# A change to a kernel

A Trainium2 kernel in Tile for eight cores. Each change is traced through the code before it is run; then its result is given, and at the end why.

## The inputs

From the reference program:

~~~python
D_MODEL = 2048
BATCH = 1
SEQ = 256
DEPTH = 1
GRID_W = 64
CTX_LEN = 256
MLA_HEADS = 8
Q_LORA = 512
KV_LORA = 256
NOPE_DIM = 128
ROPE_DIM = 64
V_DIM = 128
QK_DIM = NOPE_DIM + ROPE_DIM
ROPE_THETA = 10000.0
Q_BLOCK = 128
CHUNK = 128
SGU_GROUPS = 8
SGU_WIDTH = 1024
SGU_GROUP_DIM = SGU_WIDTH // SGU_GROUPS
D_FF = ((8 * D_MODEL // 3 + 255) // 256) * 256
N_BRANCH = 2
N_MOD = 6
EPS = 1e-6
OFF_KVC = Q_LORA
OFF_U = OFF_KVC + KV_LORA + ROPE_DIM
OFF_V = OFF_U + SGU_WIDTH
OFF_GATE = OFF_V + SGU_WIDTH
IN_COLS = OFF_GATE + N_BRANCH * D_MODEL
kernel_name = "hybrid_mla_sgu_prefix_dit_block"
_first_inputs = setup_float32
_narrow_inputs = setup_float32
~~~

The reference program's inputs, by name, type and shape, before any split over the cores:

~~~text
x: bfloat16 [1, 256, 2048]
c: bfloat16 [1, 2048]
ctx: bfloat16 [1, 256, 2048]
c_ctx: bfloat16 [2048]
w_mod: bfloat16 [1, 2048, 12288]
b_mod: bfloat16 [1, 12288]
norm1_g: bfloat16 [1, 2048]
w_in: bfloat16 [1, 2048, 6976]
q_norm_g: bfloat16 [1, 512]
kv_norm_g: bfloat16 [1, 256]
w_uq: bfloat16 [1, 512, 1536]
w_ukv: bfloat16 [1, 256, 2048]
qk_norm_q: bfloat16 [1, 192]
qk_norm_k: bfloat16 [1, 192]
sgu_norm_g: bfloat16 [1, 1024]
sgu_norm_b: bfloat16 [1, 1024]
w_spatial: bfloat16 [1, 8, 128, 128]
b_spatial: bfloat16 [1, 8, 128]
w_br_attn: bfloat16 [1, 1024, 2048]
w_br_sgu: bfloat16 [1, 1024, 2048]
w_out: bfloat16 [1, 2048, 2048]
norm2_g: bfloat16 [1, 2048]
w_ffn_in: bfloat16 [1, 2048, 11264]
w_ffn_out: bfloat16 [1, 5632, 2048]
~~~

## The kernel

This version passes the check below. Parts that the changes do not touch are left out, as marked.

~~~python
import contextlib
import ml_dtypes
import numpy as np
from concourse import bass, mybir
F32 = mybir.dt.float32
BF = mybir.dt.bfloat16
ALU = mybir.AluOpType
AF = mybir.ActivationFunctionType
AX = mybir.AxisListType
G8 = [list(range(8))]
EPS = 1e-6
WINDOW = 1100 * 1024
ALL = ("core_a", "core_b", "hbm")
def input_shard_spec():
    return {
        "x": (None, None, ALL),
        "ctx": (None, None, ALL),
        "w_uq": (None, None, ALL),
        "w_ukv": (None, None, ALL),
        "w_spatial": (None, ALL, None, None),
        "b_spatial": (None, ALL, None),
        "sgu_norm_g": (None, ALL),
# ... lines 23 to 55 left out
def kernel(tc, ins, outs):
    nc = tc.nc
    out = outs[0]
    V, S, P, PE = nc.vector, nc.scalar, nc.gpsimd, nc.tensor
# ... lines 60 to 62 left out
    with contextlib.ExitStack() as es:
# ... lines 64 to 69 left out
        def sb(name, shape, dt=BF):
            return pool.tile(shape, dt, name=name)
        def wt(name, shape, offset):
            return wp.tile(shape, BF, name=name, offset=offset)
        cnt = [0]
        def tmp(shape, dt=BF):
            cnt[0] += 1
            return tp.tile(shape, dt, name=f"tmp{cnt[0]}", tag="tmp")
        def mmt(shape, dt=F32):
            cnt[0] += 1
            return pm.tile(shape, dt, name=f"mm{cnt[0]}", tag="mm")
        def smt(shape, dt=F32):
            cnt[0] += 1
            return ps.tile(shape, dt, name=f"sm{cnt[0]}", tag="sm")
        loads = []
        def load(dst, src, nbytes=131072, after=None):
            ins = nc.sync.dma_start(out=dst, in_=src)
            total = nbytes
            dep = mybir.DependencyInfo(mybir.DependencyClass.Sync, mybir.DependencyReason.DATA)
            for name, n in reversed(loads):
                total += n
                if total > WINDOW:
                    tc.add_manual_dep(ins.ins, name, dep, reason="load window")
                    break
            if after is not None:
                tc.add_manual_dep(ins.ins, after.ins.name, dep, reason="behind the exchange")
            loads.append((ins.ins.name, nbytes))
        warm_in = sb("warm_in", [128, 512])
        V.memset(warm_in[:], 0.0)
        def warm(n):
            pw_ = smt([128, 512])
            for _ in range(n):
                PE.matmul(pw_[:], lhsT=warm_in[:, 0:128], rhs=warm_in[:], start=True, stop=True)
        RA, RB, RC, RD = 0, 16384, 45056, 69632
        ss_all = sb("ss_all", [128, 8, 4], F32)
        lrecv = sb("lrecv", [128, 8, 288])
        lat_all = sb("lat_all", [128, 8, 288])
        hx_all = sb("hx_all", [128, 8, 512])
        vs_all = sb("vs_all", [128, 8, 4], F32)
        oT_all = sb("oT_all", [128, 8, 256])
        sT_all = sb("sT_all", [128, 8, 256])
        m_all = sb("m_all", [128, 2, 8, 256])
        y_all = sb("y_all", [128, 2, 8, 260])
        y2_all = sb("y2_all", [128, 2, 8, 1], F32)
        fr = m_all
        fin = hx_all
        vecs = sb("vecs", [25, 128])
        P.memset(vecs[:], 0.0)
        wm_v = ins["w_mod"][0].rearrange("(p j) (i n) -> p j i n", j=16, i=6)
        cT = sb("cT", [128, 2, 16])
# ... lines 120 to 126 left out
        S.dma_start(out=xs[:], in_=ins["x"][0].rearrange("(t p) f -> p t f", p=128))
        S.dma_start(out=cs[:], in_=ins["ctx"][0].rearrange("(t p) f -> p t f", p=128))
        S.dma_start(out=cT[:, 0, :], in_=ins["c"][0].rearrange("(p j) -> p j", p=128))
        S.dma_start(out=cT[:, 1, :], in_=ins["c_ctx"].rearrange("(p j) -> p j", p=128))
        P.dma_start(out=const[:], in_=const_d[:, :])
        for r0, n, w, src in (
            (0, 2, 128, ins["norm1_g"][0].rearrange("(r n) -> r n", n=128)),
            (2, 2, 128, ins["norm2_g"][0].rearrange("(r n) -> r n", n=128)),
# ... lines 135 to 139 left out
        ):
            P.dma_start(out=vecs[r0:r0 + n, 0:w], in_=src)
        wm1 = wt("wm1", [128, 16, 2, 256], RA)
        j0 = 0
        for nj in (4, 4, 4, 2, 2):
            for i in range(2):
# ... lines 146 to 155 left out
        win_v = ins["w_in"][0].rearrange("(j p) n -> p j n", p=128)
        def load_win(c0, n, base, step, jn, after=None, qs=(0, 1, 2, 3)):
            for q in qs:
                load(win[:, q * jn:(q + 1) * jn, c0:c0 + n],
                     win_v[:, q * jn:(q + 1) * jn, bass.ds(pid * step + base, n)], 262144, after)
# ... lines 161 to 171 left out
        ones = sb("ones", [128, 128])
# ... lines 173 to 176 left out
        V.memset(mhalf[:], -0.5)
        def rsqrt_small(dst, src, n):
            P.tensor_tensor(dst, src, mhalf[:, 0:n], op=ALU.pow)
        with tc.collective(
            replica_groups=G8, sems=18,
            shared_outs=[t[:] for t in (ss_all, lrecv, lat_all, hx_all, vs_all, oT_all, sT_all, m_all, y_all, y2_all)],
        ) as cc:
            sems = list(cc.sems)
            def allgather(dst, src, pattern="R p f -> S p R f"):
                sem = sems.pop(0)
                inc = cc.remote_dma_broadcast_einops(dst, src, remote_sem=sem, repeat=pattern)
                trig = cc.last_trigger
                cc.wait_inc(sem, inc, acquire=[dst])
                return trig
            def alltoall(dst, src):
                sem = sems.pop(0)
                inc = cc.remote_dma_broadcast_einops(dst, src, remote_sem=sem, rearrange="R p S f -> S p R f")
                cc.wait_inc(sem, inc, acquire=[dst])
            ss = sb("ss", [128, 4], F32)
            for t in range(2):
# ... lines 197 to 199 left out
            th = sb("th", [128, 2, 16], F32)
# ... lines 201 to 208 left out
            vec = sb("vec", [128, 25], F32)
# ... lines 210 to 225 left out
            pmod = smt([128, 4, 2])
            def mod_part1(js):
                for j in js:
                    for i in range(2):
                        for b in range(2):
                            PE.matmul(pmod[:, 2 * i + b, :], lhsT=wm1[:, j, i, 128 * b:128 * b + 128], rhs=sc[:, j, :],
                                      start=(j == 0 and i == 0 and b == 0), stop=(j == 15), skip_group_check=True)
# ... lines 233 to 319 left out
            V.tensor_copy(lat[:], pls[:])
            trig = allgather(lat_all[:], lat[:])
            load_win(0, 128, 832, 128, 4, trig, (2, 3))
            load(wsp[:], ins["w_spatial"][0, 0], 65536)
            load(bsp[:], ins["b_spatial"][0], 1024)
            load(gsg[:, 0, :], ins["sgu_norm_g"][0:1, :].broadcast_to([128, 128]), 65536)
            load(gsg[:, 1, :], ins["sgu_norm_b"][0:1, :].broadcast_to([128, 128]), 65536)
            load_win(256, 256, 2880, 256, 4)
            load_win(512, 256, 4928, 256, 4)
            def slot(s, n=1):
                return lat_all[:, :, 32 * s:32 * (s + n)].rearrange("p R (s i) -> p s R i", i=32)
            def hchunk(k):
                return hx_all[:, k // 2, 256 * (k % 2):256 * (k % 2) + 256]
            warm(5)
            vg = sb("vg", [128, 2, 128], F32)
            vst = sb("vst", [128, 4], F32)
            for t in range(2):
                pvv = mmt([128, 128])
                for k in range(16):
                    PE.matmul(pvv[:], lhsT=hchunk(k)[:, 128 * t:128 * t + 128], rhs=win[:, k, 128:256],
                              start=(k == 0), stop=(k == 15))
                S.activation(vg[:, t, :], pvv[:], AF.Gelu, accum_out=vst[:, t:t + 1])
            for t in range(2):
                S.activation(tmp([128, 128])[:], vg[:, t, :], AF.Square, accum_out=vst[:, 2 + t:3 + t])
            allgather(vs_all[:], vst[:])
            wba = wt("wba", [128, 8, 256], RC + 16384)
            wbs = wt("wbs", [128, 8, 256], RC + 20480)
            wo = wt("wo", [128, 16, 256], RD)
            wm20 = wt("wm20", [128, 16, 2, 256], RA)
            blocks = {2: wm20[:, :, 0, :], 4: wm20[:, :, 1, :], 3: wt("wm23", [128, 16, 256], RC)[:],
                      5: sb("wm25", [128, 16, 256])[:]}
            def load_mod(i, after=None):
                for q in range(4):
                    load(blocks[i][:, 4 * q:4 * q + 4, :], wm_v[:, 4 * q:4 * q + 4, i, bass.ds(pid * 256, 256)], 262144,
                         after)
            def load_rows(w, nm, nj):
                for q in range(nj // 4):
                    load(w[:, 4 * q:4 * q + 4, :],
                         ins[nm][0].rearrange("(j p) n -> p j n", p=128)[:, 4 * q:4 * q + 4, :], 262144)
            load_rows(wba, "w_br_attn", 8)
            load_rows(wbs, "w_br_sgu", 8)
            load_mod(2)
            load_mod(4)
            load_rows(wo, "w_out", 16)
            gt = sb("gt", [128, 4, 256])
            def gate(b):
                pg = mmt([128, 256])
                for k in range(16):
                    PE.matmul(pg[:], lhsT=win[:, k, 256 + 128 * b:384 + 128 * b], rhs=hchunk(k),
                              start=(k == 0), stop=(k == 15))
                return lambda: S.activation(gt[:, b, :], pg[:], AF.Tanh, scale=0.5)
            def u_part():
                pu = mmt([128, 256])
                for k in range(16):
                    PE.matmul(pu[:], lhsT=win[:, k, 0:128], rhs=hchunk(k), start=(k == 0), stop=(k == 15))
                ug = sb("ug", [128, 256], F32)
                S.activation(ug[:], pu[:], AF.Gelu)
                return ug
            m2 = sb("m2", [128, 8], F32)
            def mod2(i):
                pm2 = smt([128, 2])
                for j in range(16):
                    for b in range(2):
                        PE.matmul(pm2[:, b:b + 1], lhsT=blocks[i][:, j, 128 * b:128 * b + 128],
                                  rhs=sc[:, j, 0:1], start=(j == 0 and b == 0), stop=(j == 15), skip_group_check=True)
                V.tensor_tensor(m2[:, 2 * i - 4:2 * i - 2], pm2[:], vec[:, 13 + 2 * i:15 + 2 * i], op=ALU.add)
            kvl = sb("kvl", [128, 4, 256])
            krl = sb("krl", [128, 256])
            skv = tmp([128, 5, 256])
            sqc = tmp([128, 4, 256])
            V.tensor_copy(kvl[:].rearrange("p s (R i) -> p s R i", i=32), slot(4, 4))
            V.tensor_copy(krl[:].rearrange("p (R i) -> p R i", i=32), slot(8)[:, 0])
            V.tensor_tensor(skv[:, 4, :], krl[:], krl[:], op=ALU.mult)
            V.tensor_tensor(skv[:, 0:4, :], kvl[:], kvl[:], op=ALU.mult)
            pqn = mmt([128, 256])
            pqr = mmt([128, 256])
            for j in range(4):
                PE.matmul(pqn[:], lhsT=wq[:, j, 0:128], rhs=slot(j)[:, 0], start=(j == 0), stop=(j == 3))
            pkv = [mmt([128, 2, 256]) for _ in range(2)]
            for t in range(4):
                for j in range(2):
                    PE.matmul(pkv[t // 2][:, t % 2, :], lhsT=kvl[:, 2 * (t // 2) + j, 128 * (t % 2):128 * (t % 2) + 128],
                              rhs=wkv[:, j, :], start=(t % 2 == 0 and j == 0), stop=(j == 1), skip_group_check=True)
            pst = smt([128, 2, 4])
            for t in range(4):
                c = slice(128 * (t % 2), 128 * (t % 2) + 128)
                PE.matmul(pst[:, 1, t:t + 1], lhsT=skv[:, 4, c], rhs=const[:, 384 + t // 2:385 + t // 2],
                          start=(t == 0), stop=True, skip_group_check=True)
                for j in range(2):
                    PE.matmul(pst[:, 0, t:t + 1], lhsT=skv[:, 2 * (t // 2) + j, c], rhs=ones[:, 0:1],
                              start=False, stop=(j == 1), skip_group_check=True)
            for j in range(4):
                PE.matmul(pqr[:], lhsT=wq[:, j, 128:256], rhs=slot(j)[:, 0], start=(j == 0), stop=(j == 3))
            pkr = mmt([128, 4, 128])
            for t in range(4):
                g = t // 2
                PE.matmul(pkr[:, t, :], lhsT=krl[:, 128 * (t % 2):128 * (t % 2) + 128],
                          rhs=const[:, 128 + 128 * g:256 + 128 * g], start=(t == 0), stop=True, skip_group_check=True)
            s1 = sb("s1", [128, 4], F32)
            for t in range(4):
# ... lines 420 to 496 left out
            for t in range(2):
                c = slice(128 * t, 128 * t + 128)
                sc_ = mmt([128, 512])
                PE.matmul(sc_[:], lhsT=qn[:, c], rhs=kn[:], start=True, stop=False)
                PE.matmul(sc_[:], lhsT=qr[:, c], rhs=kr[:], start=False, stop=True)
                psc.append(sc_)
            pw = smt([128, 128], BF)
            PE.transpose(pw[:], wsp[:], ident)
            gate_done = [gate(0)]
# ... lines 506 to 509 left out
            dg = [sb(f"dg{t}", [128, 128]) for t in range(2)]
            pr = [tmp([128, 512]) for t in range(2)]
            for t in range(2):
                V.reduce_max(mx[t][:], psc[t][:], axis=AX.X)
                V.scalar_tensor_tensor(nb[t][:], mx[t][:], -1.0, rq[:, t:t + 1], op0=ALU.mult, op1=ALU.mult)
                S.activation(pr[t][:], psc[t][:], AF.Exp, scale=rq[:, t:t + 1], bias=nb[t][:, 0:1],
                             accum_out=sm[t][:, 0:1])
            vs = sb("vs", [128, 4], F32)
            V.reduce_sum(vs[:], vs_all[:].rearrange("p r f -> p f r"), axis=AX.X)
            mu = sb("mu", [128, 2], F32)
            V.tensor_scalar_mul(mu[:], vs[:, 0:2], 1.0 / 1024)
            var = sb("var", [128, 2], F32)
            mu2 = sb("mu2", [128, 2], F32)
            V.tensor_tensor(mu2[:], mu[:], mu[:], op=ALU.mult)
            V.scalar_tensor_tensor(var[:], vs[:, 2:4], 1.0 / 1024, mu2[:], op0=ALU.mult, op1=ALU.subtract)
            V.tensor_scalar(var[:], var[:], 0.0, EPS, op0=ALU.max, op1=ALU.add)
            rstd = sb("rstd", [128, 2], F32)
            rsqrt_small(rstd[:], var[:], 2)
            ppt = []
            for t in range(2):
                V.reciprocal(rs[t][:], sm[t][:])
                V.tensor_scalar_mul(dg[t][:], ident, rs[t][:, 0:1])
                p_ = mmt([128, 4, 128])
                for kb in range(4):
                    PE.matmul(p_[:, kb, :], lhsT=pr[t][:, 128 * kb:128 * kb + 128], rhs=dg[t][:], start=(kb == 0),
                              stop=True, skip_group_check=True)
                ppt.append(p_)
            S.copy(pT[:, :, 0:128], ppt[0][:])
            V.tensor_copy(pT[:, :, 128:256], ppt[1][:])
            wsT = sb("wsT", [128, 128])
            S.copy(wsT[:], pw[:])
            gate_done[0]()
            po = mmt([128, 256])
            for t in range(2):
                c = slice(128 * t, 128 * t + 128)
                for kb in range(4):
                    PE.matmul(po[:, c], lhsT=vv[:, kb, :], rhs=pT[:, kb, c], start=(t == 0 and kb == 0), stop=(kb == 3),
                              skip_group_check=True)
            oT = sb("oT", [128, 256])
            V.tensor_copy(oT[:], po[:])
            allgather(oT_all[:], oT[:])
            vn = sb("vn", [128, 2, 128])
            vh = tmp([128, 2, 128], F32)
            for t in range(2):
                V.tensor_scalar(vh[:, t, :], vg[:, t, :], mu[:, t:t + 1], rstd[:, t:t + 1], op0=ALU.subtract, op1=ALU.mult)
            for t in range(2):
                V.tensor_tensor(vh[:, t, :], vh[:, t, :], gsg[:, 0, :], op=ALU.mult)
            for t in range(2):
                V.tensor_tensor(vn[:, t, :], vh[:, t, :], gsg[:, 1, :], op=ALU.add)
            gate(1)()
            pmx = mmt([128, 256])
            for t in range(2):
                c = slice(128 * t, 128 * t + 128)
                PE.matmul(pmx[:, c], lhsT=vn[:, t, :], rhs=wsT[:], start=(t == 0), stop=False, skip_group_check=True)
                PE.matmul(pmx[:, c], lhsT=ones[0:1, :], rhs=bsp[0:1, :], start=False, stop=True, skip_group_check=True)
            sT = sb("sT", [128, 256])
            V.tensor_tensor(sT[:], pmx[:], ug[:], op=ALU.mult)
            allgather(sT_all[:], sT[:])
            gate(2)()
            gate(3)()
            mT = sb("mT", [128, 2, 2, 128])
            xn = sb("xn", [128, 2, 256], F32)
            y = sb("y", [128, 2, 2, 130])
            V.memset(y[:, :, :, 128:130], 0.0)
            pbr = []
            for w, src in ((wba, oT_all), (wbs, sT_all)):
                for th in range(2):
                    c = slice(128 * th, 128 * th + 128)
                    dst = mmt([128, 2, 128])
                    for b in range(2):
                        for hh in range(8):
                            PE.matmul(dst[:, b, :], lhsT=w[:, hh, 128 * b:128 * b + 128], rhs=src[:, hh, c],
                                      start=(b == 0 and hh == 0), stop=(hh == 7), skip_group_check=True)
                    pbr.append(dst)
            for th in range(2):
                c = slice(128 * th, 128 * th + 128)
                pa, pb = pbr[th], pbr[2 + th]
                ma = tmp([128, 2, 128], F32)
                mb = tmp([128, 2, 128], F32)
                V.scalar_tensor_tensor(ma[:], gt[:, 0:2, c], 1.0, pa[:], op0=ALU.add, op1=ALU.mult)
                V.scalar_tensor_tensor(mb[:], gt[:, 2:4, c], 1.0, pb[:], op0=ALU.add, op1=ALU.mult)
                V.tensor_tensor(mT[:, th], ma[:], mb[:], op=ALU.add)
                trig = allgather(m_all[:, th], mT[:, th].rearrange("p b t -> p (b t)"))
                if th == 0:
                    load_mod(3, trig)
                    wfi = wt("wfi", [128, 16, 1408], RA)
                    wfi_v = ins["w_ffn_in"][0].rearrange("(j p) n -> p j n", p=128)
                    wfo = wt("wfo", [128, 6, 2048], RC)
                    def load_ffn(q0, q1, after):
                        for c0, n, jn, qs in ((0, 256, 4, q0), (256, 448, 2, q1)):
                            for q in qs:
                                for hf in range(2):
                                    load(wfi[:, jn * q:jn * q + jn, 704 * hf + c0:704 * hf + c0 + n],
                                         wfi_v[:, jn * q:jn * q + jn, bass.ds(pid * 704 + 5632 * hf + c0, n)],
                                         256 * n * jn, after)
                        if q1:
                            for j in range(6):
                                n = 128 if j < 5 else 64
                                for hf in range(2):
                                    load(wfo[0:n, j, 1024 * hf:1024 * hf + 1024],
                                         ins["w_ffn_out"][0, 128 * j:128 * j + n, 1024 * hf:1024 * hf + 1024], 2048 * n)
                            load_mod(5)
                    load_ffn(range(1), (), None)
            mod2(2)
            mod2(4)
            g1h = sb("g1h", [128, 2], F32)
            V.tensor_scalar_mul(g1h[:], m2[:, 0:2], 0.5)
            A2 = sb("A2", [128, 2], F32)
            V.scalar_tensor_tensor(A2[:], m2[:, 4:6], 1.0, vec[:, 2:4], op0=ALU.add, op1=ALU.mult)
            warm(4)
            r2 = sb("r2", [128, 2, 128], F32)
            for th in range(2):
                c = slice(128 * th, 128 * th + 128)
                sq2 = tmp([128, 2, 128])
                pw_ = mmt([128, 2, 128])
                for b in range(2):
                    for k in range(16):
                        PE.matmul(pw_[:, b, :], lhsT=wo[:, k, 128 * b:128 * b + 128],
                                  rhs=m_all[:, th, k // 2, 128 * (k % 2):128 * (k % 2) + 128],
                                  start=(b == 0 and k == 0), stop=(k == 15), skip_group_check=True)
                if th == 1:
                    mod2(3)
                    V.tensor_copy(y[:, 1, :, 128], m2[:, 2:4])
                for b in range(2):
                    V.scalar_tensor_tensor(xn[:, b, c], pw_[:, b, :], g1h[:, b:b + 1], xT[:, b, c], op0=ALU.mult,
                                           op1=ALU.add)
                    if b == 0:
                        S.activation(y[:, th, b, 0:128], xn[:, b, c], AF.Copy, scale=A2[:, b:b + 1])
                    else:
                        V.tensor_scalar_mul(y[:, th, b, 0:128], xn[:, b, c], A2[:, b:b + 1])
                trig = allgather(y_all[:, th], y[:, th].rearrange("p b t -> p (b t)"))
                if th == 0:
                    load_ffn(range(1, 4), range(8), trig)
                S.activation(sq2[:], xn[:, :, c], AF.Square)
                p2 = smt([128, 1])
                for b in range(2):
                    PE.matmul(p2[:], lhsT=sq2[:, b, :], rhs=ones[:, 0:1], start=(b == 0), stop=(b == 1))
                s2 = sb(f"s2{th}", [128, 1], F32)
                V.tensor_copy(s2[:], p2[:])
                allgather(y2_all[:, th], s2[:])
            S.activation(tmp([128, 1], F32)[:], mhalf[:, 0:1], AF.Silu)
            xnt = sb("xnt", [128, 2, 256], F32)
            for t in range(2):
                px = smt([128, 256])
                for b in range(2):
                    PE.transpose(px[:, 128 * b:128 * b + 128], xn[:, b, 128 * t:128 * t + 128], ident32[:])
                S.copy(xnt[:, t, :], px[:])
            warm(6)
            w5 = sb("w5", [128, 16, 128])
            act = sb("act", [128, 6, 256])
            V.memset(act[64:128, 5, :], 0.0)
            shc = sb("shc", [128, 12], F32)
            def norm2(th):
                r2c = sb(f"r2c{th}", [128, 1], F32)
                V.reduce_sum(r2c[:], y2_all[:, th].rearrange("p r f -> p (r f)"), axis=AX.X)
                V.tensor_scalar(r2c[:], r2c[:], 1.0 / 2048, EPS, op0=ALU.mult, op1=ALU.add)
                rsqrt_small(r2c[:], r2c[:], 1)
                dr = tmp([128, 128], F32)
                V.tensor_scalar_mul(dr[:], ident32[:], r2c[:, 0:1])
                pr2 = smt([128, 128])
                PE.matmul(pr2[:], lhsT=ones32[:], rhs=dr[:], start=True, stop=True)
                V.tensor_copy(r2[:, th, :], pr2[:])
            def w_a(j, k):
                return wfi[:, k, 128 * j:128 * j + 128]
            def w_b(j, k):
                return wfi[:, k, 704 + 128 * j:832 + 128 * j]
            def w_t(j, k):
                return w5[:, k, :]
            def ffn_in(cols, th):
                N = 128 + th
                per = 4 - th
                banks, views = [], []
                for g in range(0, len(cols), per):
                    n = min(per, len(cols) - g)
                    bank = mmt([128, n, N])
                    views += [bank[:, e, :] for e in range(n)]
                for k in range(16):
                    rhs = y_all[:, th, k // 2, 130 * (k % 2):130 * (k % 2) + N]
                    for e, (w, j) in enumerate(cols):
                        PE.matmul(views[e], lhsT=w(j, k), rhs=rhs, start=(k == 0 and e % per == 0), stop=(k == 15),
                                  skip_group_check=True)
                return views
            def shifts(j, a_, b_):
                n = 128 if j < 5 else 64
                V.tensor_copy(shc[0:n, 2 * j:2 * j + 1], a_[:, 128:129])
                V.tensor_copy(shc[0:n, 2 * j + 1:2 * j + 2], b_[:, 128:129])
            def swiglu(j, th, a_, b_):
                c = slice(128 * th, 128 * th + 128)
                n = 128 if j < 5 else 64
                lo = 128 - n
                ta = tmp([n, 128], F32)
                V.tensor_tensor(ta[:], a_[:, 0:128], r2[0:n, th, :], op=ALU.mult)
                sa = tmp([n, 128], F32)
                S.activation(sa[:], ta[:], AF.Silu, bias=shc[0:n, 2 * j:2 * j + 1])
                tb = tmp([n, 128], F32)
                V.tensor_tensor(tb[:], b_[:, 0:128], r2[lo:lo + n, th, :], op=ALU.mult)
                V.scalar_tensor_tensor(act[0:n, j, c], tb[:], shc[0:n, 2 * j + 1:2 * j + 2], sa[:],
                                       op0=ALU.add, op1=ALU.mult)
            def pairs(views, js):
                return [(j, views[2 * e], views[2 * e + 1]) if j < 5 else (j, views[2 * e][0:64], views[2 * e][64:128])
                        for e, j in enumerate(js)]
            cols0 = [(w, j) for j in (0, 1) for w in (w_a, w_b)]
            cols1 = [(w, j) for j in (2, 3, 4) for w in (w_a, w_b)] + [(w_t, 5)]
            v00 = pairs(ffn_in(cols0, 0), (0, 1))
            norm2(0)
            v01 = pairs(ffn_in(cols0, 1), (0, 1))
            norm2(1)
            for p in v01:
                shifts(*p)
            for (j, a_, b_), (_, a1, b1) in zip(v00, v01):
                swiglu(j, 0, a_, b_)
                swiglu(j, 1, a1, b1)
            for q in range(8):
                for hf in range(2):
                    P.tensor_copy(w5[:, 2 * q:2 * q + 2, 64 * hf:64 * hf + 64],
                                  wfi[:, 2 * q:2 * q + 2, 704 * hf + 640:704 * hf + 704])
            v11 = pairs(ffn_in(cols1, 1), (2, 3, 4, 5))
            v10 = pairs(ffn_in(cols1, 0), (2, 3, 4, 5))
            P.memset(wfo[64:128, 5, :], 0.0)
            for p in v11:
                shifts(*p)
            for (j, a_, b_) in v11:
                swiglu(j, 1, a_, b_)
            for (j, a_, b_) in v10:
                swiglu(j, 0, a_, b_)
            pP = wt("pP", [128, 2, 2048], RD)
            fo = sb("fo", [128, 2, 256])
            fin_v = fin[:].rearrange("p r (t f) -> p t r f", t=2)
            g2r = sb("g2r", [128, 256], F32)
            def ffn_out(t, q):
                pf = mmt([128, 512])
                for j in range(6):
                    PE.matmul(pf[:], lhsT=act[:, j, 128 * t:128 * t + 128], rhs=wfo[:, j, 512 * q:512 * q + 512],
                              start=(j == 0), stop=(j == 5))
                if q % 2 == 0:
                    V.tensor_copy(pP[:, t, 512 * q:512 * q + 512], pf[:])
                else:
                    S.copy(pP[:, t, 512 * q:512 * q + 512], pf[:])
                if q == 3:
                    alltoall(fr[:, t], pP[:, t, :].rearrange("p (S f) -> p S f", S=8))
            def g2_row():
                mod2(5)
                dg2 = tmp([128, 2, 128], F32)
                for b in range(2):
                    V.tensor_scalar_mul(dg2[:, b, :], ident32[:], m2[:, 6 + b:7 + b])
                pg2 = smt([128, 256])
                for b in range(2):
                    PE.matmul(pg2[:, 128 * b:128 * b + 128], lhsT=ones32[:], rhs=dg2[:, b, :], start=(b == 0),
                              stop=True, skip_group_check=True)
                V.tensor_copy(g2r[:], pg2[:])
            def finish(t):
                pz = smt([128, 256])
                for r in range(8):
                    PE.matmul(pz[:], lhsT=ident, rhs=fr[:, t, r, :], start=(r == 0), stop=(r == 7))
                gg = tmp([128, 256], F32)
                V.tensor_tensor(gg[:], pz[:], g2r[:], op=ALU.mult)
                V.tensor_tensor(fo[:, t, :], gg[:], xnt[:, t, :], op=ALU.add)
                allgather(fin_v[:, t], fo[:, t, :])
                nc.sync.dma_start(out=out[0, 128 * t:128 * t + 128, :].rearrange("p (r f) -> p r f", r=8),
                                  in_=fin_v[:, t])
            for q in range(4):
                ffn_out(1, q)
            g2_row()
            for q in range(2):
                ffn_out(0, q)
            finish(1)
            for q in range(2, 4):
                ffn_out(0, q)
            warm(9)
            finish(0)
~~~

## The check

Each version is built for the chip and then run in the instruction-level simulator with its race detector on. The run must end, and the outputs must be finite and agree with the reference within bounds. A version can fail by a data race, a semaphore race, a deadlock, NaN or inf, wrong values, a read of memory that it has not written, or a refusal by the build. The simulator fills memory that was never written with NaN and refuses most reads of bytes that still belong to an earlier tile. Tile gives a tile its slot at its first write; tiles of one tag take their slots in the order in which the code first writes them, while other ready work may be reordered; a deadlock over slots is found when the kernel is built.

## Change 1, to the kernel above

~~~diff
--- before.py
+++ after.py
@@ -109,8 +109,8 @@
         oT_all = sb("oT_all", [128, 8, 256])
         sT_all = sb("sT_all", [128, 8, 256])
         m_all = sb("m_all", [128, 2, 8, 256])
-        y_all = sb("y_all", [128, 2, 8, 260])
-        y2_all = sb("y2_all", [128, 2, 8, 1], F32)
+        y_all = sb("y_all", [128, 2, 8, 264])
+        y2_all = sb("y2_all", [128, 8, 1], F32)
         fr = m_all
         fin = hx_all
         vecs = sb("vecs", [25, 128])
@@ -348,19 +348,20 @@
             wm20 = wt("wm20", [128, 16, 2, 256], RA)
             blocks = {2: wm20[:, :, 0, :], 4: wm20[:, :, 1, :], 3: wt("wm23", [128, 16, 256], RC)[:],
                       5: sb("wm25", [128, 16, 256])[:]}
-            def load_mod(i, after=None):
-                for q in range(4):
+            def load_mod(i, after=None, qs=range(4)):
+                for q in qs:
                     load(blocks[i][:, 4 * q:4 * q + 4, :], wm_v[:, 4 * q:4 * q + 4, i, bass.ds(pid * 256, 256)], 262144,
                          after)
             def load_rows(w, nm, nj):
                 for q in range(nj // 4):
                     load(w[:, 4 * q:4 * q + 4, :],
                          ins[nm][0].rearrange("(j p) n -> p j n", p=128)[:, 4 * q:4 * q + 4, :], 262144)
+            load_mod(2)
+            load_mod(4)
             load_rows(wba, "w_br_attn", 8)
             load_rows(wbs, "w_br_sgu", 8)
-            load_mod(2)
-            load_mod(4)
             load_rows(wo, "w_out", 16)
+            load_mod(3, None, range(1))
             gt = sb("gt", [128, 4, 256])
             def gate(b):
                 pg = mmt([128, 256])
@@ -376,13 +377,15 @@
                 S.activation(ug[:], pu[:], AF.Gelu)
                 return ug
             m2 = sb("m2", [128, 8], F32)
-            def mod2(i):
-                pm2 = smt([128, 2])
-                for j in range(16):
+            def mod2(i, j0=0, j1=16, pm2=None):
+                pm2 = pm2 or smt([128, 2])
+                for j in range(j0, j1):
                     for b in range(2):
                         PE.matmul(pm2[:, b:b + 1], lhsT=blocks[i][:, j, 128 * b:128 * b + 128],
                                   rhs=sc[:, j, 0:1], start=(j == 0 and b == 0), stop=(j == 15), skip_group_check=True)
-                V.tensor_tensor(m2[:, 2 * i - 4:2 * i - 2], pm2[:], vec[:, 13 + 2 * i:15 + 2 * i], op=ALU.add)
+                if j1 == 16:
+                    V.tensor_tensor(m2[:, 2 * i - 4:2 * i - 2], pm2[:], vec[:, 13 + 2 * i:15 + 2 * i], op=ALU.add)
+                return pm2
             kvl = sb("kvl", [128, 4, 256])
             krl = sb("krl", [128, 256])
             skv = tmp([128, 5, 256])
@@ -526,6 +529,7 @@
             rstd = sb("rstd", [128, 2], F32)
             rsqrt_small(rstd[:], var[:], 2)
             ppt = []
+            pm2 = mod2(2, 0, 12)
             for t in range(2):
                 V.reciprocal(rs[t][:], sm[t][:])
                 V.tensor_scalar_mul(dg[t][:], ident, rs[t][:, 0:1])
@@ -539,6 +543,7 @@
             wsT = sb("wsT", [128, 128])
             S.copy(wsT[:], pw[:])
             gate_done[0]()
+            mod2(2, 12, 16, pm2)
             po = mmt([128, 256])
             for t in range(2):
                 c = slice(128 * t, 128 * t + 128)
@@ -569,21 +574,19 @@
             gate(3)()
             mT = sb("mT", [128, 2, 2, 128])
             xn = sb("xn", [128, 2, 256], F32)
-            y = sb("y", [128, 2, 2, 130])
-            V.memset(y[:, :, :, 128:130], 0.0)
-            pbr = []
-            for w, src in ((wba, oT_all), (wbs, sT_all)):
-                for th in range(2):
-                    c = slice(128 * th, 128 * th + 128)
+            y = sb("y", [128, 2, 2, 132])
+            V.memset(y[:, :, :, 128:132], 0.0)
+            for th in range(2):
+                c = slice(128 * th, 128 * th + 128)
+                pbr = []
+                for w, src in ((wba, oT_all), (wbs, sT_all)):
                     dst = mmt([128, 2, 128])
                     for b in range(2):
                         for hh in range(8):
                             PE.matmul(dst[:, b, :], lhsT=w[:, hh, 128 * b:128 * b + 128], rhs=src[:, hh, c],
                                       start=(b == 0 and hh == 0), stop=(hh == 7), skip_group_check=True)
                     pbr.append(dst)
-            for th in range(2):
-                c = slice(128 * th, 128 * th + 128)
-                pa, pb = pbr[th], pbr[2 + th]
+                pa, pb = pbr
                 ma = tmp([128, 2, 128], F32)
                 mb = tmp([128, 2, 128], F32)
                 V.scalar_tensor_tensor(ma[:], gt[:, 0:2, c], 1.0, pa[:], op0=ALU.add, op1=ALU.mult)
@@ -591,7 +594,7 @@
                 V.tensor_tensor(mT[:, th], ma[:], mb[:], op=ALU.add)
                 trig = allgather(m_all[:, th], mT[:, th].rearrange("p b t -> p (b t)"))
                 if th == 0:
-                    load_mod(3, trig)
+                    load_mod(3, trig, range(1, 4))
                     wfi = wt("wfi", [128, 16, 1408], RA)
                     wfi_v = ins["w_ffn_in"][0].rearrange("(j p) n -> p j n", p=128)
                     wfo = wt("wfo", [128, 6, 2048], RC)
@@ -610,17 +613,19 @@
                                          ins["w_ffn_out"][0, 128 * j:128 * j + n, 1024 * hf:1024 * hf + 1024], 2048 * n)
                             load_mod(5)
                     load_ffn(range(1), (), None)
-            mod2(2)
             mod2(4)
             g1h = sb("g1h", [128, 2], F32)
             V.tensor_scalar_mul(g1h[:], m2[:, 0:2], 0.5)
             A2 = sb("A2", [128, 2], F32)
             V.scalar_tensor_tensor(A2[:], m2[:, 4:6], 1.0, vec[:, 2:4], op0=ALU.add, op1=ALU.mult)
-            warm(4)
             r2 = sb("r2", [128, 2, 128], F32)
+            def sumsq(sq):
+                p2 = smt([128, 1])
+                for b in range(2):
+                    PE.matmul(p2[:], lhsT=sq[:, b, :], rhs=ones[:, 0:1], start=(b == 0), stop=(b == 1))
+                return p2
             for th in range(2):
                 c = slice(128 * th, 128 * th + 128)
-                sq2 = tmp([128, 2, 128])
                 pw_ = mmt([128, 2, 128])
                 for b in range(2):
                     for k in range(16):
@@ -628,7 +633,10 @@
                                   rhs=m_all[:, th, k // 2, 128 * (k % 2):128 * (k % 2) + 128],
                                   start=(b == 0 and k == 0), stop=(k == 15), skip_group_check=True)
                 if th == 1:
+                    p2 = sumsq(sq2)
                     mod2(3)
+                    V.tensor_copy(y[:, 1, 0, 130:131], p2[:])
+                    V.tensor_tensor(y[:, 1, 0, 131:132], p2[:], y[:, 1, 0, 130:131], op=ALU.subtract)
                     V.tensor_copy(y[:, 1, :, 128], m2[:, 2:4])
                 for b in range(2):
                     V.scalar_tensor_tensor(xn[:, b, c], pw_[:, b, :], g1h[:, b:b + 1], xT[:, b, c], op0=ALU.mult,
@@ -640,98 +648,125 @@
                 trig = allgather(y_all[:, th], y[:, th].rearrange("p b t -> p (b t)"))
                 if th == 0:
                     load_ffn(range(1, 4), range(8), trig)
+                sq2 = tmp([128, 2, 128])
                 S.activation(sq2[:], xn[:, :, c], AF.Square)
-                p2 = smt([128, 1])
-                for b in range(2):
-                    PE.matmul(p2[:], lhsT=sq2[:, b, :], rhs=ones[:, 0:1], start=(b == 0), stop=(b == 1))
-                s2 = sb(f"s2{th}", [128, 1], F32)
-                V.tensor_copy(s2[:], p2[:])
-                allgather(y2_all[:, th], s2[:])
             S.activation(tmp([128, 1], F32)[:], mhalf[:, 0:1], AF.Silu)
             xnt = sb("xnt", [128, 2, 256], F32)
-            for t in range(2):
+            def transpose_xn(t):
                 px = smt([128, 256])
                 for b in range(2):
                     PE.transpose(px[:, 128 * b:128 * b + 128], xn[:, b, 128 * t:128 * t + 128], ident32[:])
                 S.copy(xnt[:, t, :], px[:])
-            warm(6)
             w5 = sb("w5", [128, 16, 128])
             act = sb("act", [128, 6, 256])
             V.memset(act[64:128, 5, :], 0.0)
-            shc = sb("shc", [128, 12], F32)
             def norm2(th):
                 r2c = sb(f"r2c{th}", [128, 1], F32)
-                V.reduce_sum(r2c[:], y2_all[:, th].rearrange("p r f -> p (r f)"), axis=AX.X)
+                src = y_all[:, 1, :, 130:132] if th == 0 else y2_all[:]
+                V.reduce_sum(r2c[:], src, axis=AX.XY)
                 V.tensor_scalar(r2c[:], r2c[:], 1.0 / 2048, EPS, op0=ALU.mult, op1=ALU.add)
                 rsqrt_small(r2c[:], r2c[:], 1)
                 dr = tmp([128, 128], F32)
                 V.tensor_scalar_mul(dr[:], ident32[:], r2c[:, 0:1])
                 pr2 = smt([128, 128])
                 PE.matmul(pr2[:], lhsT=ones32[:], rhs=dr[:], start=True, stop=True)
-                V.tensor_copy(r2[:, th, :], pr2[:])
+                S.copy(r2[:, th, :], pr2[:])
             def w_a(j, k):
                 return wfi[:, k, 128 * j:128 * j + 128]
             def w_b(j, k):
                 return wfi[:, k, 704 + 128 * j:832 + 128 * j]
             def w_t(j, k):
                 return w5[:, k, :]
-            def ffn_in(cols, th):
-                N = 128 + th
-                per = 4 - th
-                banks, views = [], []
-                for g in range(0, len(cols), per):
-                    n = min(per, len(cols) - g)
-                    bank = mmt([128, n, N])
-                    views += [bank[:, e, :] for e in range(n)]
-                for k in range(16):
-                    rhs = y_all[:, th, k // 2, 130 * (k % 2):130 * (k % 2) + N]
-                    for e, (w, j) in enumerate(cols):
-                        PE.matmul(views[e], lhsT=w(j, k), rhs=rhs, start=(k == 0 and e % per == 0), stop=(k == 15),
-                                  skip_group_check=True)
-                return views
-            def shifts(j, a_, b_):
-                n = 128 if j < 5 else 64
-                V.tensor_copy(shc[0:n, 2 * j:2 * j + 1], a_[:, 128:129])
-                V.tensor_copy(shc[0:n, 2 * j + 1:2 * j + 2], b_[:, 128:129])
-            def swiglu(j, th, a_, b_):
-                c = slice(128 * th, 128 * th + 128)
-                n = 128 if j < 5 else 64
-                lo = 128 - n
-                ta = tmp([n, 128], F32)
-                V.tensor_tensor(ta[:], a_[:, 0:128], r2[0:n, th, :], op=ALU.mult)
-                sa = tmp([n, 128], F32)
-                S.activation(sa[:], ta[:], AF.Silu, bias=shc[0:n, 2 * j:2 * j + 1])
-                tb = tmp([n, 128], F32)
-                V.tensor_tensor(tb[:], b_[:, 0:128], r2[lo:lo + n, th, :], op=ALU.mult)
-                V.scalar_tensor_tensor(act[0:n, j, c], tb[:], shc[0:n, 2 * j + 1:2 * j + 2], sa[:],
-                                       op0=ALU.add, op1=ALU.mult)
-            def pairs(views, js):
-                return [(j, views[2 * e], views[2 * e + 1]) if j < 5 else (j, views[2 * e][0:64], views[2 * e][64:128])
-                        for e, j in enumerate(js)]
+            class Block:
+                def __init__(self, cols, th):
+                    self.cols, self.th, self.N, self.per = cols, th, 128 + th, 4 - th
+                    self.banks = []
+                    for g in range(0, len(cols), self.per):
+                        self.banks.append(mmt([128, min(self.per, len(cols) - g), self.N]))
+                def view(self, e):
+                    return self.banks[e // self.per][:, e % self.per, :]
+                def run(self, k0, k1):
+                    for k in range(k0, k1):
+                        rhs = y_all[:, self.th, k // 2, 132 * (k % 2):132 * (k % 2) + self.N]
+                        for e, (w, j) in enumerate(self.cols):
+                            PE.matmul(self.view(e), lhsT=w(j, k), rhs=rhs, start=(k == 0 and e % self.per == 0),
+                                      stop=(k == 15), skip_group_check=True)
+                def evict(self, sh):
+                    self.sh, self.out, th = sh, [], self.th
+                    for g, bank in enumerate(self.banks):
+                        n = bank.shape[1]
+                        if th == 1:
+                            V.tensor_copy(sh[:, self.per * g:self.per * g + n], bank[:, :, 128])
+                        o = tmp([128, n, 128], F32)
+                        V.tensor_tensor(o[:], bank[:, :, 0:128], r2[:, th:th + 1, :].broadcast_to([128, n, 128]),
+                                        op=ALU.mult)
+                        self.out.append(o)
+                def act(self):
+                    th = self.th
+                    c = slice(128 * th, 128 * th + 128)
+                    pend = []
+                    for e in range(0, len(self.cols), 2):
+                        j = self.cols[e][1]
+                        tl = lambda q: self.out[q // self.per][:, q % self.per, :]
+                        if j < 5:
+                            n, a, b, sa_, sb_ = 128, tl(e), tl(e + 1), self.sh[:, e:e + 1], self.sh[:, e + 1:e + 2]
+                        else:
+                            n = 64
+                            a, sa_ = tl(e)[0:64], self.sh[0:64, e:e + 1]
+                            if th == 1:
+                                V.tensor_copy(self.sh[0:64, e + 1:e + 2], self.sh[64:128, e:e + 1])
+                            bt = tmp([64, 128], F32)
+                            V.tensor_copy(bt[:], tl(e)[64:128])
+                            b, sb_ = bt[:], self.sh[0:64, e + 1:e + 2]
+                        sa = tmp([n, 128], F32)
+                        S.activation(sa[:], a, AF.Silu, bias=sa_)
+                        pend.append((act[0:n, j, c], b, sb_, sa))
+                    for dst, b, sb_, sa in pend:
+                        V.scalar_tensor_tensor(dst, b, sb_, sa[:], op0=ALU.add, op1=ALU.mult)
             cols0 = [(w, j) for j in (0, 1) for w in (w_a, w_b)]
             cols1 = [(w, j) for j in (2, 3, 4) for w in (w_a, w_b)] + [(w_t, 5)]
-            v00 = pairs(ffn_in(cols0, 0), (0, 1))
+            sh0 = sb("sh0", [128, 8], F32)
+            sh1 = sb("sh1", [128, 8], F32)
+            def s2():
+                p2 = sumsq(sq2)
+                t_ = sb("s21", [128, 1], F32)
+                V.tensor_copy(t_[:], p2[:])
+                return t_[:]
+            B00 = Block(cols0, 0)
+            B00.run(0, 6)
+            allgather(y2_all[:], s2())
+            transpose_xn(0)
+            transpose_xn(1)
+            B00.run(6, 12)
+            B01 = Block(cols0, 1)
+            B01.run(0, 12)
             norm2(0)
-            v01 = pairs(ffn_in(cols0, 1), (0, 1))
-            norm2(1)
-            for p in v01:
-                shifts(*p)
-            for (j, a_, b_), (_, a1, b1) in zip(v00, v01):
-                swiglu(j, 0, a_, b_)
-                swiglu(j, 1, a1, b1)
+            B00.run(12, 16)
+            B01.run(12, 16)
             for q in range(8):
                 for hf in range(2):
                     P.tensor_copy(w5[:, 2 * q:2 * q + 2, 64 * hf:64 * hf + 64],
                                   wfi[:, 2 * q:2 * q + 2, 704 * hf + 640:704 * hf + 704])
-            v11 = pairs(ffn_in(cols1, 1), (2, 3, 4, 5))
-            v10 = pairs(ffn_in(cols1, 0), (2, 3, 4, 5))
+            B00.evict(sh0)
+            B11 = Block(cols1, 1)
+            B11.run(0, 2)
+            norm2(1)
+            B01.evict(sh0)
+            B11.run(2, 4)
+            B10 = Block(cols1, 0)
+            B10.run(0, 4)
+            B01.act()
+            B00.sh = sh0
+            B00.act()
+            B11.run(4, 12)
+            B10.run(4, 8)
+            B11.run(12, 16)
             P.memset(wfo[64:128, 5, :], 0.0)
-            for p in v11:
-                shifts(*p)
-            for (j, a_, b_) in v11:
-                swiglu(j, 1, a_, b_)
-            for (j, a_, b_) in v10:
-                swiglu(j, 0, a_, b_)
+            B11.evict(sh1)
+            B11.act()
+            B10.run(8, 16)
+            B10.evict(sh1)
+            B10.act()
             pP = wt("pP", [128, 2, 2048], RD)
             fo = sb("fo", [128, 2, 256])
             fin_v = fin[:].rearrange("p r (t f) -> p t r f", t=2)
@@ -767,8 +802,14 @@
                 allgather(fin_v[:, t], fo[:, t, :])
                 nc.sync.dma_start(out=out[0, 128 * t:128 * t + 128, :].rearrange("p (r f) -> p r f", r=8),
                                   in_=fin_v[:, t])
-            for q in range(4):
-                ffn_out(1, q)
+            pfs = [mmt([128, 512]) for _ in range(3)]
+            for j in range(6):
+                for q in range(3):
+                    PE.matmul(pfs[q][:], lhsT=act[:, j, 128:256], rhs=wfo[:, j, 512 * q:512 * q + 512],
+                              start=(j == 0), stop=(j == 5))
+            for q in range(3):
+                (S.copy if q % 2 else V.tensor_copy)(pP[:, 1, 512 * q:512 * q + 512], pfs[q][:])
+            ffn_out(1, 3)
             g2_row()
             for q in range(2):
                 ffn_out(0, q)
~~~

### Trace

1. The hunks, in order.
 - `y_all` rows go from 260 to 264; `y2_all` becomes [128, 8, 1].
 - `load_mod` gains `qs`. Blocks 2 and 4 load before `wba`/`wbs`, and one quarter of block 3 loads after `wo`.
 - `mod2` gains `j0, j1, pm2`. Block 2 runs in two pieces (j 0–11, 12–15) around the `ppt` work, in one "sm" bank.
 - `y` rows become 132, and the branch matmuls run per `th`.
 - Block 3's other quarters load behind `trig`. The late `mod2(2)` and two `warm` calls go.
 - The first half's sum of squares rides in columns 130 and 131 of `y[:, 1, 0]`, so one `allgather` goes.
 - The FFN input becomes class `Block` with `run`, `evict`, `act`, using `sh0`, `sh1` and "tmp" tiles.
 - `ffn_out(1, 0..2)` becomes an interleaved loop over three "mm" banks.

2. Load order. `wm20` is 16·2·256·2 = 16384 bytes at RA, the exact range of `wm1`. `wm1` is read by `mod_part1`, whose calls are in left-out lines. `mod2(2, 0, 12)` on PE now needs block 2 before the `ppt` matmuls. Could its load queue behind something that needs `ppt`? In the new order the block 2 load precedes `wba`, `wbs` and `wo`, so no wait for their ranges stands before it. In front are the `win` loads, whose `trig` is the `lat_all` exchange, issued earlier. No printed cycle.

3. Block 3 early. `wm23` is RC..RC+8192; `wba` starts at RC+16384, so they are disjoint. Quarter 0 (`j` 0–3) loads after `wo`, and quarters 1–3 (`range(1, 4)`) after the m exchange: 16 rows in all, each once. `wfo` also covers RC and is coded before `mod2(3)`, but `mod2(3)` needs only loads issued earlier than `wfo`, so the release can come.

4. Split `mod2`. `start` is true only at j = 0, b = 0; the second piece begins at j = 12 with start false. Does anything clear the bank between? The interleaved groups (`p_`) are "mm" tiles in other banks, and the Trainium skill's PSUM page says a first matmul clears only its own 2 KiB bank. Column b = 1 finds its bit clear at j = 0 and overwrites. `pw` and `pm2` are the two live "sm" tiles; the pool depth is left out. The bias add runs only at `j1 == 16`, into `m2[:, 0:2]` from `vec[:, 17:19]`, before `g1h` reads it. `pm2 or smt(...)` relies on a tile being truthy, as an ordinary object is.

5. Packed statistic. At `th == 1`, `p2 = sumsq(sq2)` uses the `sq2` of `th` 0, since the name is rebound only later in the body. Column 130 gets bf16(p2) and 131 gets p2 − bf16(p2); the subtraction has one PSUM input, which is legal on VectorE. Both writes precede the `allgather` of `y[:, 1]`. With b = 0 the flat positions are 130 and 131 of 264, and `norm2(0)` reads `y_all[:, 1, :, 130:132]`: 8·2 values summed over `AX.XY` into F32 [128, 1]. Partition is token both times. hi + lo keeps about 16 bits. Values agree.

6. Row indices. `rhs` is `y_all[:, th, k // 2, 132 * (k % 2): … + N]`. k = 0 reads 0..128; k = 7 reads rank 3 from 132; k = 15 reads rank 7, 132..260 for N = 129. Column 128 holds the shift for th = 1, and 129–131 are not read by the matmuls.

7. Remaining statistic. `allgather(y2_all[:], s2())`: `s2` runs first and sums the `sq2` of th = 1, [128, 1] F32 to [128, 8, 1]. `norm2(1)` reads `y2_all` after that acquire. The removed exchange pops one semaphore fewer from 18, and its wait goes with it.

8. `Block` banks. th = 0: 4·128·4 = 2048 bytes, exactly one bank. th = 1: 3·129·4 = 1548 bytes. B00 takes 1 bank, B01 2 (3 + 1 columns), B11 3 (3 + 3 + 1), B10 2 (4 + 3). Starts fall on e % per == 0 at k = 0, one per bank; continued runs start false. Could PE stop on slots? At `B11.run(0, 2)`, B01's 2 and B11's 3 are held, and B00's goes after `evict`, which needs only `norm2(0)`. So five "mm" slots suffice there. With four, B11 would wait for `B01.evict`, which needs `norm2(1)` on PE behind it. The pool line is left out. The printed code keeps `pqn`, `pqr`, two `pkv` and `pkr` together, which suggests five or more but does not prove it. This stays a residual risk.

9. "tmp" slots. `B11.evict` writes 3 tiles (at most 1536 bytes; B00's is 2048, under the 2560 of `skv`). `act` then writes sa0, sa1, sa2, bt, sa3 before the final operations in code: up to 8 live. Does a smaller pool deadlock? The operation consuming sa0 depends only on sa0, the evicted tiles and `sh`. In code order it comes behind the copy into `bt`, so 3 outputs, sa0, sa1, sa2 and bt are held before it. For B00/B01: 1 + 2 outputs plus one sa. It closes for eight or more slots; the depth is left out.

10. `evict` operands. `bank[:, :, 0:128]` is PSUM and `r2[:, th:th+1, :].broadcast_to([128, n, 128])` is SBUF with a zero middle step: one PSUM input. `sh[:, 3g:3g+n]` gets columns 0–2, 3–5, 6, matching e. B00 uses `sh0` filled by `B01.evict`, coded before `B00.act()`. B10 uses `sh1`, whose column 7 on partitions 0–63 comes from `B11.act` first.

11. j = 5 in `act`. `bt` copies partitions 64..127 to 0..63 (single input), so the two-input operation has `bt` and `sa` both starting at partition 0. Quadrants match, and so does the scalar. Inside the method, `act[0:n, j, c]` resolves to the enclosing tile, since class-body names are not visible in methods. Rows 64–127 of `act[:, 5]` are memset as before.

12. `w5` is copied on GpSimd after `wfi` loads and before `B11` in code, so `w_t` reads written bytes. Both halves go to the columns `B11` expects.

13. Output. `pfs` fills three banks, each a group j = 0..5 with its own start; `ffn_out(1, 3)` does the fourth and then `alltoall`, after all four slices of `pP[:, 1]` are coded. `fr` aliases `m_all`: a sender reaches it only after every peer's `y[:, 1]`, which came after that peer's reads of `m_all`. That order also protects the remote write.

14. SBUF: `y_all` grows 128 bytes and `y` 16; `sh0`, `sh1` replace `shc`, and `s20` goes. Growth is small.

15. No fault was found in printed lines. The riskiest new access is `norm2(0)`'s read of columns 130:132, closed by the two writes coded before the `allgather` of `y[:, 1]` and its acquire. Left-out pool depths carry the remaining risk, a slot deadlock. The forecast is a pass.

Verdict before the run: it passes the check (chance of passing: 80 in 100).

### Result

The version passed the check.

## Why change 1 passed

A near version produced NaN or inf:

~~~text
concourse.bass_interp.WorkerFailure: Worker process crashed during simulation: 3 (exit code 1), 4 (exit code 1)
Worker 3 raised bass_rust.NonfiniteError: y_870 has 1 nan elements, 0.002959280303030303%
(The other workers' errors are in this exception's `raised`, and on stderr.)
~~~

From that version to this one:

~~~diff
--- before.py
+++ after.py
@@ -636,5 +636,6 @@
                     p2 = sumsq(sq2)
                     mod2(3)
-                    V.tensor_copy(y[:, 1, 0, 130:132].bitcast(F32), p2[:])
+                    V.tensor_copy(y[:, 1, 0, 130:131], p2[:])
+                    V.tensor_tensor(y[:, 1, 0, 131:132], p2[:], y[:, 1, 0, 130:131], op=ALU.subtract)
                     V.tensor_copy(y[:, 1, :, 128], m2[:, 2:4])
                 for b in range(2):
@@ -662,6 +663,6 @@
             def norm2(th):
                 r2c = sb(f"r2c{th}", [128, 1], F32)
-                src = y_all[:, 1, :, 130:132].bitcast(F32) if th == 0 else y2_all[:]
-                V.reduce_sum(r2c[:], src.rearrange("p r f -> p (r f)"), axis=AX.X)
+                src = y_all[:, 1, :, 130:132] if th == 0 else y2_all[:]
+                V.reduce_sum(r2c[:], src, axis=AX.XY)
                 V.tensor_scalar(r2c[:], r2c[:], 1.0 / 2048, EPS, op0=ALU.mult, op1=ALU.add)
                 rsqrt_small(r2c[:], r2c[:], 1)
~~~

The weakest place is the first half's sum of squares, which now rides inside the bf16 tile `y`. The version writes `V.tensor_copy(y[:, 1, 0, 130:131], p2[:])`, a value rounded to bf16, and then the remainder with `op=ALU.subtract`. Both columns hold ordinary finite bf16 numbers, and `norm2(0)` adds them over the 8 ranks into an F32 tile with `axis=AX.XY`. Column 128 of `y[:, 1]` is overwritten with `m2[:, 2:4]`, and the remaining columns of 128:132 keep the zeros of `V.memset(y[:, :, :, 128:132], 0.0)`.

The near version stored the raw F32 bits through `.bitcast(F32)`. The lower 16 bits of an F32, taken as bf16, are arbitrary and can form an all-ones exponent with a nonzero mantissa, which is NaN. The message names `y_870` with 1 NaN element at 0.002959…%. That is 1 of 33792, and 128 · 264 = 33792, the size of `y[:, 1]`. So the check likely fell on the source of the y exchange. The matmuls never read those columns, since `N` is at most 129.

The message prints no dtype, but its count of 33792 is in bf16 elements, so the rule is inferred from it: the simulator tests values in the dtype in which they are read, here bf16. What the near version would do on a chip was not run.

The trace in hindsight. The forecast was right. Step 5 decided it: it follows bf16(p2) and p2 − bf16(p2) to the sum over 8·2 values. It closes the values but never asks whether each half is finite as bf16, and step 15 rests the same access on write order alone. Steps 4, 8 and 9 rested on left-out pool depths, and step 8 took "five or more" from the tiles the passing code keeps together. The pass settles that the build finds no slot deadlock in the "mm", "sm" and "tmp" pools and that step 2's load order ends. It does not settle timing or behaviour on a chip.

To carry over. When an F32 statistic is carried in spare columns of a bf16 tile, check that each stored column is finite when read as bf16. A rounded value plus its remainder was, while raw F32 bits were not.
